# A change to a kernel

A Trainium2 kernel in raw Bass for eight cores. Each change is traced through the code before it is run; then its result is given, and at the end why.

## The inputs

From the reference program:

~~~python
D_MODEL = 1024
BATCH = 4
SEQ = 4096
DEPTH = 1
EPS = 1e-6
NEG = -1e30
CHUNK = 128
A_GROUPS = 4
A_WIDTH = D_MODEL
A_GROUP_W = A_WIDTH // A_GROUPS
B_PATTERNS = ((128, 1), (512, 4), (2048, 16))
B_NPAT = len(B_PATTERNS)
B_HEADS = 8
B_HEAD_DIM = 64
B_WIDTH = B_HEADS * B_HEAD_DIM
B_QKV = B_NPAT * 3 * B_WIDTH
N_IN = 3 * A_WIDTH + B_QKV + B_WIDTH + 2 * D_MODEL
def setup_inputs(seed: int = 0) -> dict:
    key = jax.random.key(seed)
    ks = jax.random.split(key, 12)
    f32 = jnp.float32
    x = jax.random.normal(ks[0], (BATCH, SEQ, D_MODEL), f32)
    norm_g = 1.0 + 0.02 * jax.random.normal(ks[1], (DEPTH, D_MODEL), f32)
    w_in = jax.random.normal(ks[2], (DEPTH, D_MODEL, N_IN), f32) * D_MODEL ** -0.5
    a_ws = jax.random.normal(ks[3], (DEPTH, A_GROUPS, CHUNK, CHUNK), f32) * CHUNK ** -0.5
    a_bs = 1.0 + 0.02 * jax.random.normal(ks[4], (DEPTH, A_GROUPS, CHUNK), f32)
    a_ln_g = 1.0 + 0.02 * jax.random.normal(ks[5], (DEPTH, A_WIDTH), f32)
    a_ln_b = 0.02 * jax.random.normal(ks[6], (DEPTH, A_WIDTH), f32)
    b_qn_g = 1.0 + 0.02 * jax.random.normal(ks[7], (DEPTH, B_NPAT, B_HEAD_DIM), f32)
    b_kn_g = 1.0 + 0.02 * jax.random.normal(ks[8], (DEPTH, B_NPAT, B_HEAD_DIM), f32)
    w_oa = jax.random.normal(ks[9], (DEPTH, A_WIDTH, D_MODEL), f32) * A_WIDTH ** -0.5
    w_ob = jax.random.normal(ks[10], (DEPTH, B_WIDTH, D_MODEL), f32) * B_WIDTH ** -0.5
    w_out = jax.random.normal(ks[11], (DEPTH, D_MODEL, D_MODEL), f32) * D_MODEL ** -0.5
    return {"x": x, "norm_g": norm_g, "w_in": w_in, "a_ws": a_ws, "a_bs": a_bs,
            "a_ln_g": a_ln_g, "a_ln_b": a_ln_b, "b_qn_g": b_qn_g, "b_kn_g": b_kn_g,
            "w_oa": w_oa, "w_ob": w_ob, "w_out": w_out}
~~~

## The kernel

This version passes the check below. Parts that the changes do not touch are left out, as marked.

~~~python
from dataclasses import dataclass, field
import numpy as np
import concourse.bass as bass
import concourse.mybir as mybir
from concourse.bass_utils import run_bass_kernel_spmd
F32 = mybir.dt.float32
BF16 = mybir.dt.bfloat16
ALU = mybir.AluOpType
AF = mybir.ActivationFunctionType
D = 1024
T = 2048
NCH = T // 128
# ... lines 13 to 15 left out
COL_U, COL_V, COL_G = 0, 1024, 2048
COL_QKV = 3072
COL_BG = 3072 + 4608
COL_GA = COL_BG + 512
COL_GB = COL_GA + 1024
C_MN, C_MH, C_TRIL, C_ID, C_BD, C_ONE = 0, 512, 1024, 1152, 1280, 1408
C_W = 1536
F_LNG, F_LNB, F_GQ, F_GK, F_EPS, F_EPS64, F_W = 0, 8, 16, 19, 22, 23, 24
# ... lines 24 to 31 stand in the diff
class Part:
    kind: str
    i: int = 0
    hp: int = 0
    p: int = 0
    step: int = 0
    g: int = 0
    n: int = 512
    t0: int = 0
    halo: bool = False
    is_k: bool = False
    slot: int = 0
    after: int = 0
    blocks: tuple = ()
    weights: tuple = ()
    source: str = ""
    rows: int = 8
    col: int = 0
    banks: list = field(default_factory=list)
class Order:
    def __init__(self):
        self.parts = []
        self.count = {}
        self.pend = []
        self.at = 0
        self.bank_queue = [(b, None) for b in range(8)]
        self.loads = []
        self.let_go = []
        self.step_w = {}
        self.fin_w = {}
# ... lines 62 to 66 left out
        self.own_at = {}
        self.halo_at = {}
# ... lines 69 to 74 stand in the diff
        return n
    def bank(self, part):
        assert self.bank_queue, part
        part.banks.append(self.bank_queue.pop(0))
    def release(self, bank, sem, value):
        self.bank_queue.append((bank[0], (sem, value)))
# ... lines 81 to 89 left out
    def flush(self, tag=None):
        keep = []
        for e in self.pend:
            if tag is None or e[2] == tag:
                e[1]()
# ... lines 95 to 118 stand in the diff
            n = self.number("p0a")
            pool = self.x_slots["halo" if halo else "own"]
            slot = pool.pop(0)
            pool.append(slot)
            part = Part("p0a", i=n, t0=ci, halo=halo, slot=slot, after=self.x_busy.get(slot, 0))
# ... lines 124 to 133 left out
    def qk(self, step, hp, p, is_k, halo, t0, n, col):
        box = {}
# ... lines 136 to 165 left out
    def att(self, step, hp, p, pair, lag):
# ... lines 167 to 176 left out
        def second():
# ... lines 178 to 184 left out
            self.release(part.banks[0], "acc_ok", m + 1)
        return lambda: self.submit(first, second, lag=lag, tag="att")
# ... lines 187 to 199 stand in the diff
        for s0 in range(0, nh, 512):
            n = min(512, nh - s0)
            tasks.append(self.qk(s, hp, p, True, True, T - nh + s0, n, s0 // d))
        for g in range(4):
            tasks.append(self.qk(s, hp, p, True, False, g * 512, 512, 128 + g * 512 // d))
# ... lines 205 to 208 left out
        for q0 in range(0, len(queries), 2):
            pair = queries[q0:q0 + 2]
            need = max(r * (nbo + 1) + cc + 1 for r, cc in pair) // 4
            while nv < len(vs) and nv <= need:
                rest.append(vs[nv])
                nv += 1
# ... lines 215 to 220 stand in the diff
            part = Part("fin1", i=k, hp=hp, g=g)
            self.uses(part, (self.fin_w[hp],), "bg_mm", k + 1)
            self.bank(part)
            self.parts.append(part)
            self.release(part.banks[0], "sg_ok", k + 1)
# ... lines 226 to 231 left out
        part = Part("a1", i=tc)
# ... lines 233 to 237 left out
        self.parts.append(Part(kind, i=i))
    def spatial(self, tc):
        part = Part("sp", i=tc)
# ... lines 241 to 248 left out
    def ug(self, j, g, loads):
        box = {}
# ... lines 251 to 259 left out
        def second():
            n = self.number("ug2")
            self.parts.append(Part("ug2", i=n, p=j, g=g, banks=list(box["ps"])))
            self.release(box["ps"][1], "m2_ok", n + 1)
        self.submit(first, second, lag=1)
    def mix(self, j, g, loads):
        box = {}
# ... lines 267 to 284 stand in the diff
        def first():
            part = Part("f1", i=tc)
            self.bank(part)
            self.bank(part)
            self.parts.append(part)
# ... lines 290 to 295 left out
def order_of_work():
    o = Order()
    own = [o.chunk(ci, False) for ci in range(NCH)]
    halo = [o.chunk(ci, True) for ci in range(NCH)]
# ... lines 300 to 309 stand in the diff
        halo[pend_halo.pop(0)]()
    pend_halo = list(range(11, -1, -1))
# ... lines 312 to 317 stand in the diff
        halo[pend_halo.pop(0)]()
    o.flush()
    o.lag_qk = 2
    q, now = o.step(0, 2, lag=5)
    for task in q:
        task()
# ... lines 324 to 329 stand in the diff
        for i, task in enumerate(now):
            task()
# ... lines 332 to 343 stand in the diff
            for g in range(4):
                o.gate(hp, g)()
            o.flush(tag="att")
            pend_fin = [o.merge(hp, g) for g in range(4)]
            if hp == 3:
                o.flush()
                o.plain("a0_load", 0)
                while pend_fin:
                    pend_fin.pop(0)()
        now = after
    o.flush()
# ... lines 355 to 361 stand in the diff
            o.bank(p)
            o.release(p.banks[0], "wt_ok", 1)
# ... lines 364 to 387 left out
    for G in range(4):
        for k in range(4):
# ... lines 390 to 402 left out
            if G == 3:
                for _ in range(2):
                    j, g = early.pop(0)
                    o.ug(j, g, ug_loads[j])
                    done.add((j, g))
# ... lines 408 to 415 stand in the diff
        if j == 6:
            mix_load(0)
        for g in range(4):
            if (j, g) not in done:
                o.ug(j, g, ug_loads[j])
# ... lines 421 to 432 left out
class Memory:
# ... lines 434 to 438 left out
    def at(self, name, shape, dtype, off):
        size = int(np.prod(shape[1:])) * (2 if dtype == BF16 else 4)
        assert off % 32 == 0 and off + size <= self.TOP - self.BASE, (name, off, size)
        self.made += 1
        t = self.nc.alloc_sbuf_tensor_at(f"{name}_{self.made}", list(shape), dtype, offset=self.BASE + off)
        return t, off + (size + 31) // 32 * 32
    def ring(self, name, n, shape, dtype, off):
        out = []
        for i in range(n):
            t, off = self.at(f"{name}{i}", shape, dtype, off)
            out.append(t)
        return out, off
class Queue:
# ... lines 452 to 454 left out
    def wait_ge(self, sem, value):
        if self.passed.get(id(sem), 0) < value:
            self.engine.wait_ge(sem, value)
            self.passed[id(sem)] = value
COMPUTE_SEMS = (
# ... lines 460 to 470 stand in the diff
    def __init__(self):
        self.nc = nc = bass.Bass("TRN2", target_bir_lowering=False)
        given = lambda name, shape: nc.dram_tensor(name, list(shape), F32, kind="ExternalInput").ap()
# ... lines 474 to 478 left out
        self.aws = given("aws", (128, 4, 128))
        self.bsb = given("bsb", (128, 4, 128))
# ... lines 481 to 486 stand in the diff
        for name in COMPUTE_SEMS + DMA_SEMS:
            self.sem[name] = self.semaphore(name)
# ... lines 489 to 494 stand in the diff
        self.pool_program()
        self.tensor_program()
# ... lines 497 to 500 left out
    def semaphore(self, name):
        cm = self.nc.semaphore(name)
        s = cm.__enter__()
        self.held.append(cm)
        return s
    def place(self):
        m = Memory(self.nc)
        self.bank = [self.nc.alloc_psum_tensor(f"pb{i}", [128, 512], F32) for i in range(8)]
        self.cb, off = m.at("cbf", [128, C_W], BF16, 0)
        self.cft, off = m.at("cf", [128, F_W], F32, off)
        self.ybT, off = m.at("ybT", [128, 4, T], BF16, off)
        self.hTo, off = m.at("hTo", [128, 8, T], BF16, off)
        self.wr, off = m.ring("wr", NW, [128, 8, 128], BF16, off)
        base = off
        self.hTh, off = m.at("hTh", [128, 8, T], BF16, base)
        qk_base = off
        qT0, off = m.at("qT", [128, T], BF16, off)
        kT0, off = m.at("kT", [128, 2 * T], BF16, off)
        self.sq, off = m.ring("sq", NSQ, [128, 512], BF16, off)
        self.lr, off = m.ring("lr", NLR, [128, 512], F32, off)
        self.Vaug, off = m.at("Vaug", [128, 32, 2, 128], BF16, off)
        p0 = off
        self.gbc, off = m.at("gbc", [128, D], F32, off)
        self.xt, off = m.ring("xt", NXT, [128, D], F32, off)
        self.junk, off = m.at("junk", [128, D], BF16, off)
        self.hb, off = m.ring("hb", NHB, [128, D], BF16, off)
# ... lines 527 to 533 stand in the diff
        self.sg, _ = m.ring("sg", NSG, [128, 512], F32, sg)
        self.ty, off = m.ring("ty", NTY, [128, 512], F32, off)
        e_base = off
        self.E, off = m.ring("E", NE, [128, 2, 2, 2, 128], BF16, off)
        qT1, off = m.at("qT1", [128, T], BF16, p0)
        kT1, off = m.at("kT1", [128, 2 * T], BF16, off)
        acc_b, off = m.at("acc1", [128, 2, T], F32, off)
        self.qk_bufs = ((qT0, kT0), (qT1, kT1))
        self.accs = (acc_a, acc_b)
        self.WT, off = m.at("WT", [128, 4, 128], BF16, e_base)
        self.cst, off = m.at("cst", [128, 8, 128], F32, off)
        self.awst, off = m.at("aws", [128, 4, 128], F32, qk_base)
        self.bsbt, off = m.at("bsb", [128, 4, 128], F32, off)
        self.wm, off = m.at("wm", [128, 4, 128], BF16, off)
        self.Wv, off = m.at("Wv", [128, 8, 1024], BF16, acc0)
        self.vg, _ = m.ring("vg", NVG, [128, 1024], F32, base)
        self.sT, a_tmp = m.at("sT", [128, 8, T], F32, base + 32768)
        self.vn, off = m.ring("vn", NVN, [128, 1024], BF16, off)
        self.sta, off = m.ring("sta", NSA, [128, 64], F32, off)
        assert off <= e_base and a_tmp <= acc0
        self.yaT, _ = m.at("yaT", [128, 8, T], BF16, base)
        self.gu, off = m.ring("gu", 2, [128, 512], F32, a_tmp)
        self.t2, off = m.ring("tg2", 2, [128, 512], F32, off)
        self.m2, off = m.ring("m2", 2, [128, 512], F32, off)
# ... lines 558 to 565 stand in the diff
        self.ot, off = m.ring("ot", 3, [128, D], F32, off)
        self.maskN = self.cb[:, C_MN:C_MN + 512]
# ... lines 568 to 576 left out
    def last_scores_on_buf(self, step):
        before = step - 1 if step < 3 else step - 2
        if step == 3:
            return 0
        return 2 * self.order.pairs_of_step.get(before, 0)
    def k_view(self, step, p):
        d = PATTERNS[p][1]
        return self.buf_of(step)[1][:, 0:d * (128 + T // d)].rearrange("p (r j) -> p r j", r=d)
# ... lines 585 to 591 stand in the diff
    def sync_program(self):
        nc, S, q = self.nc, self.sem, Queue(self.nc.sync)
        pairs = self.order.count["att1"]
        nc.sync.dma_start(out=self.cft[:], in_=self.cf).then_inc(S["cf_in"], 16)
        for part in self.order.parts:
            i = part.i
            if part.kind == "p0a":
                if part.after:
                    q.wait_ge(S["hb_ok"], part.after)
                src = self.xh if part.halo else self.xo
                nc.sync.dma_start(out=self.xt[part.slot][:], in_=src[part.t0 * 128:(part.t0 + 1) * 128, :]).then_inc(
                    self.x_in[part.slot], 16)
            elif part.kind == "a0_load":
# ... lines 605 to 610 stand in the diff
                    self.stored[i % 3], 16)
        for k in range(3):
            q.wait_ge(self.stored[k], 16 * len(range(k, NCH, 3)))
    def pool_program(self):
        nc, S, q, gp = self.nc, self.sem, Queue(self.nc.gpsimd), self.nc.gpsimd
        w3 = lambda name, c0, n: self.w[name].rearrange("(kc p) c -> p kc c", p=128)[:, :, c0:c0 + n]
        gp.dma_start(out=self.cb[:], in_=self.cbf).then_inc(S["cb_in"], 16)
# ... lines 618 to 625 stand in the diff
            elif part.kind == "wv_load":
                q.wait_ge(S["yb_ok"], 12)
                for n in range(2):
                    gp.dma_start(out=self.Wv[:, :, n * 512:(n + 1) * 512], in_=w3("w_in", COL_V + n * 512, 512)).then_inc(
# ... lines 630 to 635 left out
            elif part.kind == "wout_load":
                q.wait_ge(S["ya_ok"], 32)
# ... lines 638 to 640 left out
            elif part.kind == "c2":
                q.wait_ge(S["ya_ok"], 32)
                q.wait_ge(S["m1_ok"], i + 1)
                q.wait_ge(S["mm_ok"], i + 1)
                gp.tensor_tensor(self.mT[:, part.p, part.g * 512:(part.g + 1) * 512], self.m1[i % 2][:], self.mm[i % 2][:],
                                 ALU.add).then_inc(S["mt_ok"], 1)
    def tensor_program(self):
        S, q, tn = self.sem, Queue(self.nc.tensor), self.nc.tensor
        o = self.order
        def own(bank):
            if bank[1] is not None:
                name, value = bank[1]
                q.wait_ge(S[name], value)
            return self.bank[bank[0]]
        for part in o.parts:
            kind, i = part.kind, part.i
            if kind == "p0b":
# ... lines 658 to 660 left out
                for kc in range(8):
                    ins = tn.transpose(tv[:, kc, :], self.hb[i % NHB][:, kc * 128:(kc + 1) * 128], self.ident)
                ins.then_inc(S["tp_mm"], 1)
            elif kind == "qk1":
                w, loaded, value = self.weight(part.weights[0])
                q.wait_ge(loaded, value)
                q.wait_ge(S["hT_ok"], self.chunks_in(part.halo, part.t0, part.t0 + part.n))
                ps = own(part.banks[0])
                src = self.hTh if part.halo else self.hTo
                for kc in range(8):
                    ins = tn.matmul(ps[:, 0:part.n], w[:, kc, :], src[:, kc, part.t0:part.t0 + part.n], start=(kc == 0),
# ... lines 672 to 678 left out
            elif kind == "v":
                w, loaded, value = self.weight(part.weights[0])
                q.wait_ge(loaded, value)
                ps = own(part.banks[0])
                d = PATTERNS[part.p][1]
                for bi, (r, cb) in enumerate(part.blocks):
# ... lines 685 to 687 left out
                    src = self.hTh if halo else self.hTo
                    for kc in range(8):
                        ins = tn.matmul(ps[:, bi * 128:(bi + 1) * 128], src[:, kc, ssl(first + r, 128, d)], w[:, kc, :],
                                        start=(kc == 0), stop=(kc == 7))
                ins.then_inc(S["v_mm"], 1)
            elif kind == "att1":
# ... lines 694 to 696 left out
                for bi, (r, cc) in enumerate(part.blocks):
                    for pc in range(2):
                        for h in range(2):
                            rows = slice(64 * h, 64 * h + 64)
                            k0, c0 = 128 * (cc + pc), (bi * 2 + pc) * 128
                            ins = tn.matmul(sb[h][:, c0:c0 + 128], kv[rows, r, k0:k0 + 128],
                                            qv[rows, r, 128 * cc:128 * cc + 128], start=True, stop=True)
                            if bi == 1 and pc == 1:
                                ins.then_inc(S["sc_mm"], 1)
            elif kind == "att2":
# ... lines 707 to 709 left out
                for bi, (r, cc) in enumerate(part.blocks):
                    q.wait_ge(S["mk_ok"], 2 * i + bi + 1)
                    for h in range(2):
                        for pc in range(2):
                            blk = r * (nbo + 1) + cc + pc
                            c0 = (bi * 2 + h) * 128
                            q.wait_ge(S["v_ok"], o.v_of_group[part.step, blk // 4])
# ... lines 717 to 730 stand in the diff
                for g in range(4):
                    ins = tn.transpose(tv[:, g, :], self.wm[:, g, :], self.ident)
                ins.then_inc(S["wt_mm"], 1)
            elif kind == "a0_2":
                q.wait_ge(S["wt_ok"], 1)
                ps = own(part.banks[0])
                for g in range(4):
                    ins = tn.matmul(ps[:, g * 128:(g + 1) * 128], self.ones_m, self.WT[:, g, :], start=True, stop=True)
                ins.then_inc(S["rowsum_mm"], 1)
            elif kind == "a1":
                for n in range(2):
                    q.wait_ge(S[f"wv_in{n}"], 16)
                    ps = own(part.banks[n])
                    for kc in range(8):
                        ins = tn.matmul(ps[:], self.hTo[:, kc, i * 128:(i + 1) * 128], self.Wv[:, kc, n * 512:(n + 1) * 512],
                                        start=(kc == 0), stop=(kc == 7))
                    ins.then_inc(S["vp_mm"], 1)
            elif kind == "sp":
                q.wait_ge(S["vn_ok"], i + 1)
                q.wait_ge(S["wt_ok"], 1)
                for jb in range(2):
                    ps = own(part.banks[jb])
                    for jj in range(4):
                        j = jb * 4 + jj
                        ins = tn.matmul(ps[:, jj * 128:(jj + 1) * 128], self.vn[i % NVN][:, j * 128:(j + 1) * 128],
                                        self.WT[:, j // 2, :], start=True, stop=True)
                    ins.then_inc(S["sp_mm"], 1)
            elif kind == "ug1":
                for n in range(2):
                    w, loaded, value = self.weight(part.weights[n])
                    q.wait_ge(loaded, value)
                    ps = own(part.banks[n])
                    for kc in range(8):
                        ins = tn.matmul(ps[:], w[:, kc, :], self.hTo[:, kc, part.g * 512:(part.g + 1) * 512], start=(kc == 0),
                                        stop=(kc == 7))
# ... lines 766 to 778 stand in the diff
                    ins.then_inc(S["c1_mm"], 1)
            elif kind == "f1":
                q.wait_ge(S["mt_ok"], 32)
                for n in range(2):
                    q.wait_ge(S[f"wo_in{n}"], 16)
                    ps = own(part.banks[n])
                    for kc in range(8):
                        ins = tn.matmul(ps[:], self.mT[:, kc, i * 128:(i + 1) * 128], self.wout[:, kc, n * 512:(n + 1) * 512],
                                        start=(kc == 0), stop=(kc == 7))
                    ins.then_inc(S["fo_mm"], 1)
    def scalar_program(self):
        nc, S, q, sc = self.nc, self.sem, Queue(self.nc.scalar), self.nc.scalar
        o = self.order
        n_qk, n_c1 = o.count["qk2"], o.count["c1"]
        x_use = [0] * (NXT + 2)
        sc.dma_start(out=self.gbc[:], in_=self.g_bc).then_inc(S["g_in"], 16)
        q.wait_ge(S["cf_in"], 16)
        for part in o.parts:
            kind, i = part.kind, part.i
            if kind == "p0a":
                x_use[part.slot] += 1
                q.wait_ge(self.x_in[part.slot], 16 * x_use[part.slot])
# ... lines 801 to 803 left out
                sc.activation(self.junk[:], xt[:], AF.Square, accum_out=st[:, 0:1]).then_inc(S["p0_ssq"], 1)
                q.wait_ge(S["p0_ssq"], i + 1)
                sc.activation(st[:, 1:2], st[:, 0:1], AF.Ln, bias=self.eps, scale=1.0 / D).then_inc(S["p0_ln"], 1)
                q.wait_ge(S["p0_ln"], i + 1)
                sc.activation(st[:, 2:3], st[:, 1:2], AF.Exp, scale=-0.5).then_inc(S["p0_rstd"], 1)
            elif kind == "qk1":
# ... lines 810 to 812 left out
                sc.activation(self.sq[i % NSQ][:, 0:part.n], self.bank[part.banks[0][0]][:, 0:part.n], AF.Square).then_inc(
                    S["sq_ok"], 1)
            elif kind == "qk2":
# ... lines 816 to 819 left out
                sc.activation(lr, self.bank[part.banks[1][0]][:, 0:part.n], AF.Ln, bias=self.eps64, scale=1.0).then_inc(
                    S["ln_ok"], 1)
                q.wait_ge(S["ln_ok"], i + 1)
                sc.activation(lr, lr, AF.Exp, scale=-0.5).then_inc(S["rs_ok"], 1)
            elif kind == "att1":
                if i >= NE:
                    q.wait_ge(S["pv_mm"], i + 1 - NE)
                for h in range(2):
                    q.wait_ge(S["sc_mm"], 2 * i + h + 1)
                    sc.activation(self.E[i % NE][:, h].rearrange("p b c q -> p (b c q)"), self.bank[part.banks[h][0]][:],
# ... lines 830 to 838 stand in the diff
                q.wait_ge(S["acc_ok"], o.pairs_of_step[3 * part.hp + 2])
                if i >= NTY:
                    q.wait_ge(S["yb_ok"], i + 1 - NTY)
                sc.activation(ty[0:64, :], acc[64:128, 0, tsl], AF.Ln).then_inc(S["ty_ln"], 1)
                sc.activation(ty[64:128, :], acc[0:64, 1, tsl], AF.Ln).then_inc(S["ty_ln"], 1)
                q.wait_ge(S["ty_ln"], 2 * i + 2)
                sc.activation(ty[:], ty[:], AF.Exp, scale=-1.0).then_inc(S["ty_ex"], 1)
# ... lines 846 to 853 left out
            elif kind == "ln":
                st = self.sta[i % NSA]
                q.wait_ge(S["ag_ok"], 4 * i + 4)
                sc.activation(st[:, 48:52], st[:, ssl(57, 4, 2)], AF.Ln, bias=self.eps, scale=1.0).then_inc(S["lnv_ok"], 1)
                q.wait_ge(S["lnv_ok"], i + 1)
                sc.activation(st[:, 52:56], st[:, 48:52], AF.Exp, scale=-0.5).then_inc(S["lnr_ok"], 1)
            elif kind == "ev":
                q.wait_ge(S["yb_ok"], 16)
                q.wait_ge(S["sp_mm"], 2 * i + 1)
                sc.activation(self.sT[:, 0:4, i * 128:(i + 1) * 128],
                              self.bank[part.banks[0][0]][:].rearrange("p (j i) -> p j i", j=4), AF.Copy).then_inc(S["s0_ok"], 1)
            elif kind == "ug1":
                if i >= 2:
                    q.wait_ge(S["ya_ok"], i - 1)
                q.wait_ge(S["ug_mm"], 2 * i + 1)
                sc.activation(self.gu[i % 2][:], self.bank[part.banks[0][0]][:], AF.Gelu_apprx_tanh).then_inc(S["gu_ok"], 1)
# ... lines 870 to 886 stand in the diff
    def vector_program(self):
        nc, S, q, ve = self.nc, self.sem, Queue(self.nc.vector), self.nc.vector
        o = self.order
        v_aug = list(self.Vaug[:].ap[0])
        cst_p = list(self.cst[:].ap[0])
        ve.memset(self.Vaug[:], 1.0).then_inc(S["va_set"], 1)
        q.wait_ge(S["cf_in"], 16)
        q.wait_ge(S["g_in"], 16)
        for part in o.parts:
            kind, i = part.kind, part.i
            if kind == "p0a":
                q.wait_ge(S["p0_rstd"], i + 1)
                if i >= NHB:
                    q.wait_ge(S["tp_mm"], i + 1 - NHB)
                ve.scalar_tensor_tensor(self.hb[i % NHB][:], self.xt[part.slot][:], self.st[i % NST][:, 2:3], self.gbc[:],
                                        ALU.mult, ALU.mult).then_inc(S["hb_ok"], 1)
            elif kind == "p0b":
                q.wait_ge(S["tp_mm"], i + 1)
                tv = self.bank[part.banks[0][0]][:].bitcast(BF16).rearrange("p (k t) -> p k t", k=8)
                dst = self.hTh if part.halo else self.hTo
                ve.tensor_copy(dst[:, :, part.t0 * 128:(part.t0 + 1) * 128], tv).then_inc(S["hT_ok"], 1)
            elif kind == "qk2":
# ... lines 909 to 912 left out
                if part.step == 3:
                    q.wait_ge(S["hb_ok"], 2 * NCH)
# ... lines 915 to 932 left out
            elif kind == "att1":
                q.wait_ge(S["ex_ok"], 2 * i + 2)
                q.wait_ge(S["cb_in"], 16)
                for bi, (r, cc) in enumerate(part.blocks):
                    mk = self.maskH if cc == 0 else self.maskN
                    ev = self.E[i % NE][:, :, bi].rearrange("p h c q -> p h (c q)")
                    ve.tensor_tensor(ev, ev, mk.rearrange("p (h x) -> p h x", h=2), ALU.mult).then_inc(S["mk_ok"], 1)
            elif kind == "att2":
# ... lines 941 to 947 left out
                if part.p == 0:
                    if part.hp >= 2:
                        q.wait_ge(S["yb_ok"], 4 * (part.hp - 1))
                    if part.hp == 1:
                        q.wait_ge(S["hb_ok"], 2 * NCH)
                    ve.tensor_copy(av, ov).then_inc(S["acc_ok"], 1)
                else:
                    q.wait_ge(S["acc_ok"], o.pairs_of_step[part.step - 1])
# ... lines 956 to 965 stand in the diff
                q.wait_ge(S["ty_ex"], i + 1)
                ve.tensor_tensor(ty[0:64, :], ty[0:64, :], acc[0:64, 0, tsl], ALU.mult).then_inc(S["ty_mul"], 1)
                ve.tensor_tensor(ty[64:128, :], ty[64:128, :], acc[64:128, 1, tsl], ALU.mult).then_inc(S["ty_mul"], 1)
                q.wait_ge(S["ty_mul"], 2 * i + 2)
                q.wait_ge(S["sg_ok"], i + 1)
                ve.scalar_tensor_tensor(self.ybT[:, part.hp, tsl], ty[:], 0.5, self.sg[i % NSG][:], ALU.mult, ALU.mult).then_inc(
                    S["yb_ok"], 1)
            elif kind == "a0_0":
                q.wait_ge(S["aws_in"], 16)
                for g in range(4):
                    ins = ve.tensor_tensor(self.wm[:, g, :], self.awst[:, g, :], self.trilW, ALU.mult)
                ins.then_inc(S["wm_ok"], 1)
            elif kind == "a0_1":
# ... lines 979 to 981 left out
                ve.tensor_copy(self.WT[:], tv[:, 0:4, :]).then_inc(S["wt_ok"], 1)
            elif kind == "a0_3":
                q.wait_ge(S["rowsum_mm"], 1)
                q.wait_ge(S["bsb_in"], 16)
                ps = self.bank[part.banks[0][0]]
                for j in range(8):
                    g = j // 2
                    ins = ve.scalar_tensor_tensor(self.cst[:, j, :], ps[:, g * 128:(g + 1) * 128],
                                                  self.cft[:, F_LNB + j:F_LNB + j + 1], self.bsbt[:, g, :], ALU.mult, ALU.add)
                ins.then_inc(S["cst_ok"], 1)
            elif kind == "a1":
                k, st = i % 4, self.sta[(i // 4) % NSA]
                q.wait_ge(S["yb_ok"], 16)
                for n in range(2):
                    q.wait_ge(S["vg_ok"], 2 * i + n + 1)
                    ve.bn_stats(st[:, 12 * k + 6 * n:12 * k + 6 * n + 6], self.vg[i % NVG][:, n * 512:(n + 1) * 512]).then_inc(
# ... lines 998 to 1011 left out
            elif kind == "ug2":
# ... lines 1013 to 1019 left out
                ve.scalar_tensor_tensor(self.sa[i % 2][:].rearrange("p (a i) -> p a i", a=4),
                                        self.sT[:, j, tsl].rearrange("p (a i) -> p a i", a=4),
                                        self.cft[:, F_LNG + j:F_LNG + j + 1], bass.AP(self.cst, j * 128, [cst_p, [0, 4], [1, 128]]),
                                        ALU.mult, ALU.add).then_inc(S["sa_ok"], 1)
                pg = self.bank[part.banks[1][0]]
                q.wait_ge(S["t2_ok"], i + 1)
                ve.scalar_tensor_tensor(self.m2[i % 2][:], self.t2[i % 2][:], 1.0, pg[:], ALU.add, ALU.mult).then_inc(S["m2_ok"], 1)
                q.wait_ge(S["gm_ok"], i + 1)
                q.wait_ge(S["m2_ok"], i + 1)
                q.wait_ge(S["vn_ok"], NCH)
                ve.scalar_tensor_tensor(self.yaT[:, j, tsl], self.gu[i % 2][:], 0.5, self.m2[i % 2][:], ALU.mult,
                                        ALU.mult).then_inc(S["ya_ok"], 1)
# ... lines 1032 to 1044 stand in the diff
                if i >= 3:
                    q.wait_ge(self.stored[i % 3], 16 * (i // 3))
                for n in range(2):
                    q.wait_ge(S["fo_mm"], 2 * i + n + 1)
                    ve.scalar_tensor_tensor(self.ot[i % 3][:, n * 512:(n + 1) * 512], self.bank[part.banks[n][0]][:], 0.5,
                                            self.xf[i % 3][:, n * 512:(n + 1) * 512], ALU.mult, ALU.add).then_inc(S["ot_ok"], 1)
# ... lines 1051 to 1104 left out
~~~

## The check

Each version is built for the chip and then run in the instruction-level simulator with its race detector on. The run must end, and the outputs must be finite and agree with the reference within bounds. A version can fail by a data race, a semaphore race, a deadlock, NaN or inf, wrong values, a read of memory that it has not written, or a refusal by the build. The simulator fills memory that was never written with NaN and refuses most reads of bytes that still belong to an earlier tile. The race detector takes semaphore waits and drains, with what follows from them, as order. Queue order serves between TensorE's matmuls and transposes, except in the row-tile case below; on another engine it does not order a compute instruction's write after an earlier compute instruction's read, whatever the distance. It also counts as data races, when nothing orders them, two engines on one PSUM bank and 32-partition quadrant, reads included; two matmuls from different row tiles of one tiling mode into one bank and quadrant; and two Pool instructions in which different Q7 cores both read or both write the same 16 partitions, the cores being counted from each operand's start partition. A wait on an engine's compute instruction covers its earlier compute instructions. Most reads of SBUF or PSUM bytes last written under another tensor's name are refused, padding included.

## Change 1, to the kernel above

~~~diff
--- before.py
+++ after.py
@@ -24,8 +24,9 @@
 NW = 8
 NXT, NHB, NST = 4, 4, 3
 NSQ, NLR, NE = 4, 3, 4
-NTG, NSG, NTY = 2, 4, 2
+NSG, NTY = 4, 2
 NVG, NVN, NSA = 8, 6, 3
+FILL_EARLY, FILL = 0.25, 0.37
 def ssl(start, n, step):
     return slice(start, start + (n - 1) * step + 1, step)
 @dataclass
@@ -69,6 +70,10 @@
         self.x_slots = {"own": list(range(NXT + 2)), "halo": list(range(NXT))}
         self.x_busy = {}
         self.lag_qk = 1
+        self.turn = -1
+        self.n_dense = 0
+        self.fills = 0
+        self.credit = 0.0
     def number(self, kind):
         n = self.count.get(kind, 0)
         self.count[kind] = n + 1
@@ -95,24 +100,34 @@
             else:
                 keep.append(e)
         self.pend = keep
-    def load(self, source, col, rows=8):
+    def load(self, source, col, slot, rows=8):
         k = len(self.loads)
-        self.loads.append((source, col, rows))
+        mine = [i for i, at in enumerate(self.loads) if at[0] == slot]
+        self.loads.append((slot, len(mine) + 1))
         self.let_go.append(None)
-        self.parts.append(Part("w_load", i=k, source=source, col=col, rows=rows, slot=k % NW))
+        self.parts.append(Part("w_load", i=k, source=source, col=col, rows=rows, slot=slot, after=mine[-1] if mine else -1))
         return k
+    def in_turn(self, source, col, rows=8):
+        self.turn += 1
+        return self.load(source, col, self.turn % NW, rows)
+    def dense(self, col):
+        self.n_dense += 1
+        return self.load("w_in", col, 6 + self.n_dense % 2)
     def uses(self, part, loads, sem, value):
         part.weights = loads
         for k in loads:
             self.let_go[k] = (sem, value)
-    def weights_of(self, hp, p):
-        if (hp, p) not in self.step_w:
+    def weights_of(self, s, q_and_k=True, v=True):
+        if s < 12:
+            hp, p = s // 3, s % 3
             c = COL_QKV + p * 1536 + hp * 128
-            self.step_w[hp, p] = (self.load("w_in", c), self.load("w_in", c + 512), self.load("w_in", c + 1024))
-        return self.step_w[hp, p]
+            have = self.step_w.setdefault((hp, p), [None, None, None])
+            for n in ((0, 1) if q_and_k else ()) + ((2,) if v else ()):
+                if have[n] is None:
+                    have[n] = self.load("w_in", c + 512 * n, 2 * n + s % 2)
     def gate_weights(self, hp):
         if hp not in self.fin_w:
-            self.fin_w[hp] = self.load("w_in", COL_BG + hp * 128)
+            self.fin_w[hp] = self.dense(COL_BG + hp * 128)
         return self.fin_w[hp]
     def chunk(self, ci, halo):
         def first():
@@ -187,13 +202,11 @@
     def step(self, hp, p, prefetch=True, lag=3):
         tasks, rest = [], []
         s = hp * 3 + p
-        if p == 2:
-            self.gate_weights(hp)
         d = PATTERNS[p][1]
         nbo = NCH // d
-        self.weights_of(hp, p)
-        if s + 1 < 12 and prefetch:
-            self.weights_of((s + 1) // 3, (s + 1) % 3)
+        self.weights_of(s)
+        if prefetch:
+            self.weights_of(s + 1, v=s < 3)
         for g in range(4):
             tasks.append(self.qk(s, hp, p, False, False, g * 512, 512, g * 512 // d))
         nh = 128 * d
@@ -215,6 +228,19 @@
             rest.append(self.att(s, hp, p, pair, lag))
         rest += vs[nv:]
         return tasks, rest
+    def fill(self, share):
+        self.credit += share
+        while self.credit >= 1 and self.fills < 64:
+            self.credit -= 1
+            k = self.fills
+            self.fills += 1
+            if k % 4 == 0:
+                self.fill_w = self.dense(COL_GA + k // 4 * 128)
+            part = Part("fill", i=k, p=k // 4, g=k % 4)
+            self.uses(part, (self.fill_w,), "gp_mm", k + 1)
+            self.bank(part)
+            self.parts.append(part)
+            self.release(part.banks[0], "gp_act" if k % 2 else "gp_dve", k // 2 + 1)
     def gate(self, hp, g):
         def first():
             k = self.number("fin1")
@@ -267,18 +293,16 @@
         def first():
             n = self.number("c1")
             part = Part("c1", i=n, p=j, g=g)
-            self.uses(part, loads, "c1_mm", 4 * n + 4)
-            for _ in range(4):
+            self.uses(part, loads, "c1_mm", 2 * n + 2)
+            for _ in range(2):
                 self.bank(part)
             self.parts.append(part)
             box["ps"] = part.banks
-            self.release(part.banks[0], "ta_ok", n + 1)
-            self.release(part.banks[1], "tb_ok", n + 1)
         def second():
             n = self.number("c2")
             self.parts.append(Part("c2", i=n, p=j, g=g, banks=list(box["ps"])))
-            self.release(box["ps"][2], "m1_ok", n + 1)
-            self.release(box["ps"][3], "mm_ok", n + 1)
+            self.release(box["ps"][0], "m1_ok", n + 1)
+            self.release(box["ps"][1], "mm_ok", n + 1)
         self.submit(first, second, lag=1)
     def last(self, tc):
         box = {}
@@ -300,10 +324,11 @@
     q, rest = o.step(0, 0, prefetch=False)
     for task in (own[0:8] + [q[0]] + own[8:12] + [q[1]] + own[12:16] + [q[2], halo[15], halo[14], q[3]]):
         task()
-    o.weights_of(0, 1)
+    o.weights_of(1)
     pend_halo = [13, 12]
     for i, task in enumerate(q[4:] + rest):
         task()
+        o.fill(FILL_EARLY)
         if i % 4 == 3 and pend_halo:
             halo[pend_halo.pop(0)]()
     while pend_halo:
@@ -312,6 +337,7 @@
     q, rest = o.step(0, 1)
     for i, task in enumerate(q + rest):
         task()
+        o.fill(FILL_EARLY)
         if i % 2 == 1 and pend_halo:
             halo[pend_halo.pop(0)]()
     while pend_halo:
@@ -324,6 +350,8 @@
     pend_fin = []
     for n in range(2, 12):
         hp, p = n // 3, n % 3
+        if p == 2:
+            o.gate_weights(hp)
         nq, after = o.step((n + 1) // 3, (n + 1) % 3, lag=5 if n + 2 < 12 else 3) if n + 1 < 12 else ([], [])
         o.flush(tag="qk")
         qi = 0
@@ -332,12 +360,14 @@
             if qi < len(nq):
                 nq[qi]()
                 qi += 1
+            o.fill(FILL)
             if i % 3 == 2 and pend_fin:
                 pend_fin.pop(0)()
         for task in nq[qi:]:
             task()
         while pend_fin:
             pend_fin.pop(0)()
+        o.weights_of(n + 2, q_and_k=False)
         if n == 9:
             o.plain("wv_load", 0)
         if p == 2:
@@ -355,7 +385,7 @@
     ug_loads = {}
     def ug_load(j):
         if j < 8 and j not in ug_loads:
-            ug_loads[j] = (o.load("w_in", COL_U + j * 128), o.load("w_in", COL_G + j * 128))
+            ug_loads[j] = (o.in_turn("w_in", COL_U + j * 128), o.in_turn("w_in", COL_G + j * 128))
     def a0(part):
         p = Part(f"a0_{part}")
         if part == 1:
@@ -408,8 +438,7 @@
     mix_loads = {}
     def mix_load(j):
         if j < 8 and j not in mix_loads:
-            mix_loads[j] = (o.load("w_in", COL_GA + j * 128), o.load("w_in", COL_GB + j * 128),
-                            o.load("w_oa", j * 128), o.load("w_ob", j * 128, rows=4))
+            mix_loads[j] = (o.in_turn("w_oa", j * 128), o.in_turn("w_ob", j * 128, rows=4))
     ug_load(0)
     for j in range(8):
         ug_load(j + 1)
@@ -460,11 +489,11 @@
     "p0_ssq", "p0_ln", "p0_rstd", "hb_ok", "tp_mm", "hT_ok",
     "qk_mm", "sq_ok", "ss_mm", "ln_ok", "rs_ok", "qk_ok",
     "va_set", "v_mm", "v_ok", "sc_mm", "ex_ok", "mk_ok", "pv_mm", "acc_ok",
-    "bg_mm", "tg_ok", "sg_ok", "ty_ln", "ty_ex", "ty_mul", "yb_ok",
+    "bg_mm", "tg_ok", "gp_mm", "gp_act", "gp_dve", "sg_ok", "ty_ln", "ty_ex", "ty_mul", "yb_ok",
     "wm_ok", "wt_mm", "wt_ok", "rowsum_mm", "cst_ok",
     "vp_mm", "vg_ok", "bn_ok", "ag_ok", "lnv_ok", "lnr_ok", "vn_ok", "sp_mm", "s0_ok", "s1_ok",
     "ug_mm", "gu_ok", "t2_ok", "sa_ok", "gm_ok", "m2_ok", "ya_ok",
-    "c1_mm", "ta_ok", "tb_ok", "m1_ok", "mm_ok", "mt_ok", "fo_mm", "ot_ok",
+    "c1_mm", "th_ok", "m1_ok", "mm_ok", "mt_ok", "fo_mm", "ot_ok",
 )
 DMA_SEMS = ("cf_in", "cb_in", "g_in", "wv_in0", "wv_in1", "aws_in", "bsb_in", "wo_in0", "wo_in1")
 class Program:
@@ -481,6 +510,7 @@
         self.cbf = given("cbf", (128, C_W))
         self.cf = given("cf", (128, F_W))
         self.out = nc.dram_tensor("out", [T, D], F32, kind="ExternalOutput").ap()
+        self.gates = nc.dram_tensor("gates", [2, 8, 4, 128, 512], F32, kind="Internal").ap()
         self.order = order_of_work()
         self.held = []
         self.sem = {}
@@ -489,6 +519,8 @@
         self.w_in = [self.semaphore(f"w_in{i}") for i in range(NW)]
         self.x_in = [self.semaphore(f"x_in{i}") for i in range(NXT + 2)]
         self.xf_in = [self.semaphore(f"xf_in{i}") for i in range(3)]
+        self.g_out = [self.semaphore(f"g_out{i}") for i in range(2)]
+        self.g_back = [self.semaphore(f"g_back{i}") for i in range(4)]
         self.stored = [self.semaphore(f"stored{i}") for i in range(3)]
         self.place()
         self.sync_program()
@@ -527,7 +559,7 @@
         self.st, off = m.ring("st", NST, [128, 4], F32, off)
         acc0 = off
         acc_a, off = m.at("acc", [128, 2, T], F32, off)
-        self.tg, off = m.ring("tg", NTG, [128, 512], F32, off)
+        self.gs, off = m.ring("gs", 2, [128, 512], F32, off)
         sg = off
         xtx, off = m.ring("xtx", 2, [128, D], F32, sg)
         self.xt = self.xt + xtx
@@ -558,8 +590,7 @@
         self.sa, off = m.ring("sa2", 2, [128, 512], F32, off)
         self.mT, off = m.at("mT", [128, 8, T], BF16, base + 32768)
         self.wout, off = m.at("wout", [128, 8, 1024], BF16, off)
-        self.ta, off = m.ring("ta", 2, [128, 512], F32, off)
-        self.tb, off = m.ring("tbb", 2, [128, 512], F32, off)
+        self.gl, off = m.ring("gl", 4, [128, 2, 512], F32, base + 65536)
         self.m1, off = m.ring("m1", 2, [128, 512], F32, off)
         self.mm, off = m.ring("m2c", 2, [128, 512], F32, off)
         self.xf, off = m.ring("xf", 3, [128, D], F32, base)
@@ -585,7 +616,8 @@
     def q_view(self, step, p):
         return self.buf_of(step)[0][:].rearrange("p (r j) -> p r j", r=PATTERNS[p][1])
     def weight(self, k):
-        return self.wr[k % NW], self.w_in[k % NW], 16 * (k // NW + 1)
+        slot, nth = self.order.loads[k]
+        return self.wr[slot], self.w_in[slot], 16 * nth
     def chunks_in(self, halo, t0, t1):
         at = self.order.halo_at if halo else self.order.own_at
         return max(at[ci] for ci in range(t0 // 128, (t1 - 1) // 128 + 1))
@@ -605,6 +637,19 @@
                 q.wait_ge(S["sc_mm"], 2 * pairs)
                 nc.sync.dma_start(out=self.awst[:], in_=self.aws).then_inc(S["aws_in"], 16)
                 nc.sync.dma_start(out=self.bsbt[:], in_=self.bsb).then_inc(S["bsb_in"], 16)
+            elif part.kind == "fill":
+                q.wait_ge(S["gp_act" if i % 2 else "gp_dve"], i // 2 + 1)
+                nc.sync.dma_start(out=self.gates[part.p // 8, part.p % 8, part.g], in_=self.gs[i % 2][:]).then_inc(
+                    self.g_out[i % 2], 16)
+            elif part.kind == "c1":
+                for n in range(2):
+                    q.wait_ge(self.g_out[n], 16 * 32)
+                q.wait_ge(S["ya_ok"], 32)
+                if i >= 4:
+                    q.wait_ge(S["m1_ok"], i - 3)
+                    q.wait_ge(S["mm_ok"], i - 3)
+                nc.sync.dma_start(out=self.gl[i % 4][:], in_=self.gates[:, part.p, part.g].rearrange("w p c -> p w c")).then_inc(
+                    self.g_back[i % 4], 16)
             elif part.kind == "f2":
                 q.wait_ge(S["ot_ok"], 2 * i + 2)
                 nc.sync.dma_start(out=self.out[i * 128:(i + 1) * 128, :], in_=self.ot[i % 3][:]).then_inc(
@@ -618,8 +663,8 @@
         for part in self.order.parts:
             i = part.i
             if part.kind == "w_load":
-                if i >= NW:
-                    name, value = self.order.let_go[i - NW]
+                if part.after >= 0:
+                    name, value = self.order.let_go[part.after]
                     q.wait_ge(S[name], value)
                 gp.dma_start(out=self.wr[part.slot][:, 0:part.rows, :], in_=w3(part.source, part.col, 128)).then_inc(
                     self.w_in[part.slot], 16)
@@ -717,14 +762,14 @@
                             ins = tn.matmul(po[:, c0:c0 + 128], self.Vaug[:, blk, h, :], E[:, h, bi, pc, :], start=(pc == 0),
                                             stop=(pc == 1))
                 ins.then_inc(S["pv_mm"], 1)
-            elif kind == "fin1":
+            elif kind == "fin1" or kind == "fill":
                 w, loaded, value = self.weight(part.weights[0])
                 q.wait_ge(loaded, value)
                 ps = own(part.banks[0])
                 for kc in range(8):
                     ins = tn.matmul(ps[:], w[:, kc, :], self.hTo[:, kc, part.g * 512:(part.g + 1) * 512], start=(kc == 0),
                                     stop=(kc == 7))
-                ins.then_inc(S["bg_mm"], 1)
+                ins.then_inc(S["bg_mm" if kind == "fin1" else "gp_mm"], 1)
             elif kind == "a0_1":
                 q.wait_ge(S["wm_ok"], 1)
                 tv = own(part.banks[0])[:].bitcast(BF16).rearrange("p (k t) -> p k t", k=8)
@@ -766,13 +811,11 @@
                     ins.then_inc(S["ug_mm"], 1)
             elif kind == "c1":
                 tsl = slice(part.g * 512, (part.g + 1) * 512)
-                for n, (src, rows) in enumerate(((self.hTo, 8), (self.hTo, 8), (self.yaT, 8), (self.ybT, 4))):
+                q.wait_ge(S["ya_ok"], 32)
+                q.wait_ge(S["yb_ok"], 16)
+                for n, (src, rows) in enumerate(((self.yaT, 8), (self.ybT, 4))):
                     w, loaded, value = self.weight(part.weights[n])
                     q.wait_ge(loaded, value)
-                    if n == 2:
-                        q.wait_ge(S["ya_ok"], 32)
-                    if n == 3:
-                        q.wait_ge(S["yb_ok"], 16)
                     ps = own(part.banks[n])
                     for kc in range(rows):
                         ins = tn.matmul(ps[:], w[:, kc, :], src[:, kc, tsl], start=(kc == 0), stop=(kc == rows - 1))
@@ -830,9 +873,14 @@
                                   AF.Exp, scale=8.0).then_inc(S["ex_ok"], 1)
             elif kind == "fin1":
                 q.wait_ge(S["bg_mm"], i + 1)
-                if i >= NTG:
-                    q.wait_ge(S["sg_ok"], i + 1 - NTG)
-                sc.activation(self.tg[i % NTG][:], self.bank[part.banks[0][0]][:], AF.Tanh, scale=0.5).then_inc(S["tg_ok"], 1)
+                if i >= NSG:
+                    q.wait_ge(S["yb_ok"], i + 1 - NSG)
+                sc.activation(self.sg[i % NSG][:], self.bank[part.banks[0][0]][:], AF.Tanh, scale=0.5).then_inc(S["tg_ok"], 1)
+            elif kind == "fill" and i % 2 == 1:
+                q.wait_ge(S["gp_mm"], i + 1)
+                if i >= 2:
+                    q.wait_ge(self.g_out[1], 16 * (i // 2))
+                sc.activation(self.gs[1][:], self.bank[part.banks[0][0]][:], AF.Copy).then_inc(S["gp_act"], 1)
             elif kind == "fin2":
                 acc, tsl = self.accs[part.hp % 2], slice(part.g * 512, (part.g + 1) * 512)
                 ty = self.ty[i % NTY]
@@ -870,17 +918,10 @@
                 q.wait_ge(S["ug_mm"], 2 * i + 2)
                 sc.activation(self.t2[i % 2][:], self.bank[part.banks[1][0]][:], AF.Tanh, scale=0.5).then_inc(S["t2_ok"], 1)
             elif kind == "c1":
-                q.wait_ge(S["ya_ok"], 32)
-                if i >= 2:
-                    q.wait_ge(S["m1_ok"], i - 1)
-                q.wait_ge(S["c1_mm"], 4 * i + 1)
-                sc.activation(self.ta[i % 2][:], self.bank[part.banks[0][0]][:], AF.Tanh, scale=0.5).then_inc(S["ta_ok"], 1)
-                if i >= 2:
-                    q.wait_ge(S["mm_ok"], i - 1)
-                q.wait_ge(S["c1_mm"], 4 * i + 2)
-                sc.activation(self.tb[i % 2][:], self.bank[part.banks[1][0]][:], AF.Tanh, scale=0.5).then_inc(S["tb_ok"], 1)
+                q.wait_ge(self.g_back[i % 4], 16 * (i // 4 + 1))
+                sc.activation(self.gl[i % 4][:], self.gl[i % 4][:], AF.Tanh, scale=0.5).then_inc(S["th_ok"], 1)
             elif kind == "f1":
-                q.wait_ge(S["c1_mm"], 4 * n_c1)
+                q.wait_ge(S["c1_mm"], 2 * n_c1)
                 if i >= 3:
                     q.wait_ge(S["ot_ok"], 2 * (i - 2))
                 sc.dma_start(out=self.xf[i % 3][:], in_=self.xo[i * 128:(i + 1) * 128, :]).then_inc(self.xf_in[i % 3], 16)
@@ -956,10 +997,13 @@
                     ve.tensor_tensor(av, ov, av, ALU.add).then_inc(S["acc_ok"], 1)
             elif kind == "fin1":
                 q.wait_ge(S["tg_ok"], i + 1)
-                if i >= NSG:
-                    q.wait_ge(S["yb_ok"], i + 1 - NSG)
-                ve.scalar_tensor_tensor(self.sg[i % NSG][:], self.tg[i % NTG][:], 1.0, self.bank[part.banks[0][0]][:], ALU.add,
+                ve.scalar_tensor_tensor(self.sg[i % NSG][:], self.sg[i % NSG][:], 1.0, self.bank[part.banks[0][0]][:], ALU.add,
                                         ALU.mult).then_inc(S["sg_ok"], 1)
+            elif kind == "fill" and i % 2 == 0:
+                q.wait_ge(S["gp_mm"], i + 1)
+                if i >= 2:
+                    q.wait_ge(self.g_out[0], 16 * (i // 2))
+                ve.tensor_copy(self.gs[0][:], self.bank[part.banks[0][0]][:]).then_inc(S["gp_dve"], 1)
             elif kind == "fin2":
                 acc, tsl = self.accs[part.hp % 2], slice(part.g * 512, (part.g + 1) * 512)
                 ty = self.ty[i % NTY]
@@ -1032,13 +1076,12 @@
             elif kind == "c2":
                 if i >= 2:
                     q.wait_ge(S["mt_ok"], i - 1)
-                q.wait_ge(S["ta_ok"], i + 1)
-                q.wait_ge(S["c1_mm"], 4 * i + 3)
-                ve.scalar_tensor_tensor(self.m1[i % 2][:], self.ta[i % 2][:], 1.0, self.bank[part.banks[2][0]][:], ALU.add,
+                q.wait_ge(S["th_ok"], i + 1)
+                q.wait_ge(S["c1_mm"], 2 * i + 1)
+                ve.scalar_tensor_tensor(self.m1[i % 2][:], self.gl[i % 4][:, 0, :], 1.0, self.bank[part.banks[0][0]][:], ALU.add,
                                         ALU.mult).then_inc(S["m1_ok"], 1)
-                q.wait_ge(S["tb_ok"], i + 1)
-                q.wait_ge(S["c1_mm"], 4 * i + 4)
-                ve.scalar_tensor_tensor(self.mm[i % 2][:], self.tb[i % 2][:], 1.0, self.bank[part.banks[3][0]][:], ALU.add,
+                q.wait_ge(S["c1_mm"], 2 * i + 2)
+                ve.scalar_tensor_tensor(self.mm[i % 2][:], self.gl[i % 4][:, 1, :], 1.0, self.bank[part.banks[1][0]][:], ALU.add,
                                         ALU.mult).then_inc(S["mm_ok"], 1)
             elif kind == "f2":
                 q.wait_ge(self.xf_in[i % 3], 16 * (i // 3 + 1))
~~~

### Trace

1. The diff, hunk by hunk.
 - Constants: NTG goes; FILL_EARLY = 0.25 and FILL = 0.37 come in.
 - Order state: `turn`, `n_dense`, `fills`, `credit`.
 - Weight loads: `load` takes an explicit slot. Steps use slots 0 to 5, `dense` uses 6 and 7, `in_turn` rotates over 8.
 - `step`: `gate_weights` moves to the main loop; V weights are prefetched separately.
 - `fill`: up to 64 gate-projection parts, one bank each, semaphores gp_mm, gp_act, gp_dve.
 - `mix`: c1 takes 2 banks instead of 4, released by m1_ok and mm_ok.
 - `order_of_work`: three `o.fill` calls, a late V load, `in_turn` loads.
 - Semaphores: ta_ok and tb_ok go; th_ok, g_out[2] and g_back[4] come in. A DRAM tensor `gates` is added.
 - Memory: ring `gs` (2) replaces `tg`; ring `gl` (4) at base + 65536 replaces ta and tb.
 - SP: stores `gs` to `gates`, loads `gl` back. Pool: waits by `part.after`.
 - TensorE: fill shares fin1's code; c1 has two products.
 - ScalarE and VectorE: fin1 works in place in `sg`; fills are evacuated by parity; c1 applies Tanh in place in `gl`; c2 reads `gl`.

2. Weight slots. Does any load overwrite a live weight? `after=mine[-1]` names the previous load of that slot, and Pool waits for its `let_go`. `weight` returns `16 * nth`, where nth counts loads of that slot. For dense, the first load gives 6 + 1 % 2 = 7, the next 6, then 7. Step 0 uses slots 0, 2, 4 and step 1 uses 1, 3, 5. Each semaphore has one DMA outstanding, since the next waits for the matmuls that consumed the previous. `let_go` is read after the whole order exists, so a later `uses` is included. Closed by `q.wait_ge(S[name], value)`.

3. fin1 in place. ScalarE writes `sg[i % 4]` after `yb_ok >= i - 3`, the last reader of that slot. VectorE waits `tg_ok >= i + 1`, then reads and writes the same elements. One PSUM input (the bank) and one SBUF input are legal. The bank is released by sg_ok, after both readers, and the tg_ok wait keeps them apart. Closed.

4. Fill data path, first trips. Fill 0: bank to `gs[0]` by VectorE, gp_dve = 1; SP waits 0 // 2 + 1 = 1 and stores, g_out[0] = 16. Fill 1: ScalarE to `gs[1]`, gp_act = 1, g_out[1] = 16. Fill 2 waits g_out[0] >= 16 before rewriting `gs[0]`. The release values `k // 2 + 1` match. `gs` is 2 × 2048 bytes, the size of the removed `tg`, in its place. Closed for as many fills as exist.

5. How many fills exist? SP at c1 demands `q.wait_ge(self.g_out[n], 16 * 32)` for both n, so exactly 64 fills must have been issued. `fill` appends a part only `while self.credit >= 1 and self.fills < 64`; no call drains a remainder. The credit must therefore sum to at least 64.

6. Tasks in a step. Q tasks: 4 queries; halo keys over `range(0, nh, 512)` with nh = 128·d; 4 own keys. For d = 1 nh = 128 gives 1, for d = 4 nh = 512 gives 1. So `q` has 9 tasks for p = 0 and p = 1.
 `rest` holds attention pairs plus V groups. There are 16 query blocks per step (d·nbo = 16), two per pair, so 8 pairs. V groups hold four blocks, as `blk // 4` in att2 and `// 4` in `need` show, over d·(nbo + 1) blocks: 17 for p = 0 gives 5; 20 for p = 1 gives 5; 32 for p = 2 gives 8. The lines building `vs` and `queries` are left out, but the index arithmetic and the two-block shape of `E` fix these counts. So `rest` has 13, 13 and 16 tasks.

7. Credit.
 - Step 0: `q[4:] + rest` = 5 + 13 = 18 calls at 0.25 = 4.5.
 - Step 1: `q + rest` = 9 + 13 = 22 calls at 0.25 = 5.5. Running total 10.
 - Main loop n = 2 to 11, one `o.fill(FILL)` per task of `now`: p = 2 at n = 2, 5, 8, 11 gives 4 × 16 = 64; p = 0 at n = 3, 6, 9 gives 39; p = 1 at n = 4, 7, 10 gives 39. Sum 142 calls at 0.37 = 52.54.
 - Total 62.54, so 62 fills, numbered 0 to 61.

 Could rounding or another caller add two? The shortfall is 1.46, far beyond rounding, and the diff adds only these three calls. The fill call stands outside `if qi < len(nq)`, so all 142 were counted already; 64 would need at least 146.

8. Consequence. Even fills 0, 2, … 60 are 31, odd fills 1, … 61 are 31. Each g_out ends at 31 × 16 = 496. SP's first c1 waits for 512. No other instruction increments g_out. SP never issues the `gl` load, so g_back[0] stays 0. ScalarE's c1 part waits `16 * (0 // 4 + 1)` = 16 on it for ever; th_ok stays 0; VectorE's first c2 stops at `th_ok >= 1`; m1_ok stays 0; Pool's c2 and the final stage stop behind it. The hang is independent of schedule.

9. Memory of `gl`. `mT` starts at base + 32768 and takes 8 × 2048 × 2 = 32768 bytes, so `wout` starts at base + 65536 and takes 16384. `gl` has four slots of 4096 at the same base + 65536: an exact overlap. Is it ordered? `wout_load` shows only the ya_ok wait; its DMA lines and its place in the order are left out. Were it after the last c2 in Pool's queue, the waits there on mm_ok would order it; earlier, it would race with `gl`. In either case no `gl` load is issued because of step 8, so this cannot come first.

10. c1 and c2 otherwise. `c1_mm` is 2 per part, and the waits 2·i + 1, 2·i + 2 and `2 * n_c1` agree. The reuse wait `m1_ok >= i - 3` at i = 4 asks for 1, the reader of slot 0. `th_ok` covers both halves in one instruction. The Trainium skill's DMA page says that only a full count of 16 means the data of a DMA has landed, and the g_back waits are full counts. Counts are sound.

11. Weighing. The overlap of `gl` and `wout` is possible and depends on an unseen position. The missing two fills are fixed by the printed constants and hold on every schedule, and they stop SP before any `gl` load. The forecast is that the run stops with SP waiting for 512 on semaphores that end at 496.

Verdict before the run: it deadlocks (chance of passing: 5 in 100).

### Result

The version deadlocked.

~~~text
DeadlockException: Deadlock detected!
simulate(): machine quiescent with 5 timeline(s) still parked — deadlock:
  Core 0: PE waits for PL, PL waits for PE.
  Core 0: PE is stuck at I-7414 (EventSemaphore, just before kernel.py:770): w_in6 (Sem174) is 144 and must be >= 160. PL I-565 (DMACopy, kernel.py:669) would add 16, but comes 1 instruction after I-564, where PL is stuck; 4 more instructions would add to it.
  Core 0: PL is stuck at I-564 (EventSemaphore, just before kernel.py:669): bg_mm (Sem120) is 12 and must be >= 16. PE I-7549 (Matmult, kernel.py:770) would add 1, but comes 135 instructions after I-7414, where PE is stuck; 3 more instructions would add to it.
  Core 0: DVE is stuck at I-12726 (EventSemaphore, just before kernel.py:1006): gp_mm (Sem122) is 60 and must be >= 61. PE I-7423 (Matmult, kernel.py:770) would add 1, but comes 9 instructions after I-7414, where PE is stuck; 1 more instruction would add to it.
  Core 0: SP is stuck at I-325 (EventSemaphore, just before kernel.py:642): gp_dve (Sem124) is 30 and must be >= 31. DVE I-12728 (TensorCopy, kernel.py:1006) would add 1, but comes 2 instructions after I-12726, where DVE is stuck.
  Core 0: ACT is stuck at I-11126 (EventSemaphore, just before kernel.py:872): sc_mm (Sem115) is 188 and must be >= 189. PE I-7476 (Matmult, kernel.py:747) would add 1, but comes 62 instructions after I-7414, where PE is stuck; 3 more instructions would add to it.
~~~

## Trying a fix

Step 2 missed a cycle on the dense slots. PE is the line lacking w_in6: 144 of 160, the tenth load of slot 6. PL holds that load until bg_mm is 16, but it is 12. Before n = 11 there are 14 fill loads and three gate loads. `o.gate_weights(hp)` then makes load 18 (slot 6), fill 56 load 19 (slot 7), fill 60 load 20 (slot 6). Load 20 needs fin1 12 to 15, which PE reaches only after fill 60. The early gate load beside `dense` set this off. A gate load after the step's fills makes every slot wait look backwards. Steps 5 to 8 hold behind it: 62 fills, 64 demanded. `gl` also covers `wout`, and `vn` lies on `gs`.

~~~diff
--- before.py
+++ after.py
@@ -351,6 +351,4 @@
     for n in range(2, 12):
         hp, p = n // 3, n % 3
-        if p == 2:
-            o.gate_weights(hp)
         nq, after = o.step((n + 1) // 3, (n + 1) % 3, lag=5 if n + 2 < 12 else 3) if n + 1 < 12 else ([], [])
         o.flush(tag="qk")
@@ -372,4 +370,5 @@
             o.plain("wv_load", 0)
         if p == 2:
+            o.gate_weights(hp)
             for g in range(4):
                 o.gate(hp, g)()
@@ -383,4 +382,6 @@
         now = after
     o.flush()
+    while o.fills < 64:
+        o.fill(1)
     ug_loads = {}
     def ug_load(j):
@@ -591,5 +592,5 @@
         self.mT, off = m.at("mT", [128, 8, T], BF16, base + 32768)
         self.wout, off = m.at("wout", [128, 8, 1024], BF16, off)
-        self.gl, off = m.ring("gl", 4, [128, 2, 512], F32, base + 65536)
+        self.gl, off = m.ring("gl", 4, [128, 2, 512], F32, off)
         self.m1, off = m.ring("m1", 2, [128, 512], F32, off)
         self.mm, off = m.ring("m2c", 2, [128, 512], F32, off)
@@ -1038,4 +1039,6 @@
                 q.wait_ge(S["yb_ok"], 16)
                 for n in range(2):
+                    q.wait_ge(self.g_out[n], 16 * 32)
+                for n in range(2):
                     q.wait_ge(S["vg_ok"], 2 * i + n + 1)
                     ve.bn_stats(st[:, 12 * k + 6 * n:12 * k + 6 * n + 6], self.vg[i % NVG][:, n * 512:(n + 1) * 512]).then_inc(
~~~

Gate load 20 now waits only for fills 56 to 59, already ahead of it. The drain issues fills 62 and 63, so each g_out ends at 512. VectorE's a1 waits for both before statistics that likely precede every `vn` write. `gl` ends at base + 98304 and `m1` and `mm` at base + 106496, over scratch finished before ya_ok 32 and over `Wv`, read before c1. The main risk is a race in a later stage that no run has reached. Chance of passing: 84 in 100.

The patched version passed the check.

The pass confirms that the patch as a whole clears the cycle and that 64 fills are issued; nothing was run on a chip. It cures the fault. It gives up loading gate weights ahead of a step's tasks, and it places fills 62 and 63, which change 1 never issued, after the steps. The text before the run says that steps 5 to 8 hold; the counts of 62 and 64 do, but step 8's account of where the queues stop does not. No run tested alone the `gl` move or VectorE's wait before `vn`. That wait rests partly on a left-out writer, called likely, and may be more order than needed.

## Why change 1 failed

The deciding rule comes from the code: each queue stops at its unmet wait, so a slot's release must precede the new weight's first user. Before the change, `slot=k % NW` reused a slot only eight loads later. The second rule: a wait for a count needs that many increments issued. A chip would hang too; the Trainium skill's hang page lists unsatisfiable semaphore waits as a cause.

The trace in hindsight. Right outcome, wrong cause. Steps 5 to 8 decided it with a real but later fault.

Step 2, "Closed by `q.wait_ge(S[name], value)`", holds for overwriting, but the step never asks whether that wait can be met.

Step 4 compares `gs` with the removed `tg` only in size and place. Readers of `tg` were finished by `yb_ok`; those of `gs` are DMAs.

Step 8, "Each g_out ends at 31 × 16 = 496", is false here: neither g_out can pass 480. Its stops for ScalarE at c1, VectorE at c2 and Pool at c2 are false too: all three stop in the main loop, at `sc_mm` 189, `gp_mm` 61 and `bg_mm` 16.

Step 9, "because of step 8", is false: no `gl` load is issued, but the weight-slot cycle is the reason.

Step 11, "SP waiting for 512", is false: SP waits for `gp_dve` 31. Its statement that the missing two fills stop SP before any `gl` load is false for the same reason.

The message supports 62 fills: after `gp_mm` 60 only two increments remain. The 512 hang was thus not run; the patched version removes it with `while o.fills < 64:`. Step 9's overlap stays untested; its order rested on left-out lines, and the patched version moves `gl` to `off`.

To carry over. When a change puts weights of two kinds into shared slots, check for each load that the instructions releasing the slot's previous weight are issued before the new weight's first user, numbering the loads across both kinds.
